# A change to a kernel

A Trainium2 kernel in raw Bass. Each change is traced through the code before it is run; then its result is given, and at the end why.

## The inputs

From the reference program:

~~~python
D_MODEL = 2048
BATCH = 1
SEQ = 256
DEPTH = 1
HEAD_DIM = 128
MIX_HEADS = D_MODEL // HEAD_DIM
FOX_HEADS = MIX_HEADS // 4
SWA_HEADS = MIX_HEADS // 2
SWA_KV_HEADS = SWA_HEADS // 4
GLA_HEADS = MIX_HEADS - FOX_HEADS - SWA_HEADS
GLA_DK = HEAD_DIM // 2
GLA_DV = HEAD_DIM
GLA_GATE_RANK = 16
GLA_TAU = 16.0
GLA_CHUNK = 64
MIX_WIDTH = MIX_HEADS * HEAD_DIM
Q_BLOCK = 128
SWA_WINDOW = 128
NUM_BUCKETS = 32
T5_MAX_DISTANCE = 128
XATTN_HEADS = 4
MEM_LEN = 256
D_FF = ((8 * D_MODEL // 3 + 255) // 256) * 256
CONV_WIDTH = 3
EPS = 1e-6
IN_SPLITS = (FOX_HEADS * HEAD_DIM, FOX_HEADS * HEAD_DIM, FOX_HEADS * HEAD_DIM, FOX_HEADS,
             SWA_HEADS * HEAD_DIM, SWA_KV_HEADS * HEAD_DIM, SWA_KV_HEADS * HEAD_DIM,
             GLA_HEADS * GLA_DK, GLA_HEADS * GLA_DK, GLA_HEADS * GLA_DV, GLA_HEADS * GLA_DV,
             GLA_GATE_RANK)
IN_COLS = sum(IN_SPLITS)
IN_SPLIT_POINTS = tuple(int(v) for v in np.cumsum(IN_SPLITS)[:-1])
def setup_inputs(seed: int = 0) -> dict:
    key = jax.random.key(seed)
    ks = jax.random.split(key, 24)
    nrm = jax.random.normal
    f32 = jnp.float32
    XW = XATTN_HEADS * HEAD_DIM
    return {
        'x': nrm(ks[0], (BATCH, SEQ, D_MODEL), f32),
        'mem': nrm(ks[1], (BATCH, MEM_LEN, D_MODEL), f32),
        'w_in': nrm(ks[2], (DEPTH, D_MODEL, IN_COLS), f32) * D_MODEL ** -0.5,
        'b_fox_f': 3.0 + 0.5 * nrm(ks[3], (DEPTH, FOX_HEADS), f32),
        'swa_sinks': 0.5 * nrm(ks[4], (DEPTH, SWA_HEADS), f32),
        't5_bias': 0.5 * nrm(ks[5], (NUM_BUCKETS, SWA_HEADS), f32),
        'w_gla_gate': nrm(ks[6], (DEPTH, GLA_GATE_RANK, GLA_HEADS * GLA_DK), f32) * GLA_GATE_RANK ** -0.5,
        'b_gla_gate': 0.1 * nrm(ks[7], (DEPTH, GLA_HEADS * GLA_DK), f32),
        'gla_norm': 1.0 + 0.02 * nrm(ks[8], (DEPTH, GLA_DV), f32),
        'w_mix_out': nrm(ks[9], (DEPTH, MIX_WIDTH, D_MODEL), f32) * MIX_WIDTH ** -0.5,
        'norm_mix': 1.0 + 0.02 * nrm(ks[10], (DEPTH, D_MODEL), f32),
        'norm_xattn': 1.0 + 0.02 * nrm(ks[11], (DEPTH, D_MODEL), f32),
        'norm_mem': 1.0 + 0.02 * nrm(ks[12], (DEPTH, D_MODEL), f32),
        'wq_x': nrm(ks[13], (DEPTH, D_MODEL, XW), f32) * D_MODEL ** -0.5,
        'wkv_x': nrm(ks[14], (DEPTH, D_MODEL, 2 * XW), f32) * D_MODEL ** -0.5,
        'wo_x': nrm(ks[15], (DEPTH, XW, D_MODEL), f32) * XW ** -0.5,
        'norm_ffn': 1.0 + 0.02 * nrm(ks[16], (DEPTH, D_MODEL), f32),
        'w_up': nrm(ks[17], (DEPTH, D_MODEL, 2 * D_FF), f32) * D_MODEL ** -0.5,
        'conv_w': nrm(ks[18], (DEPTH, CONV_WIDTH, 2 * D_FF), f32) * CONV_WIDTH ** -0.5,
        'conv_b': 0.02 * nrm(ks[19], (DEPTH, 2 * D_FF), f32),
        'w_down': nrm(ks[20], (DEPTH, D_FF, D_MODEL), f32) * D_FF ** -0.5,
        'final_norm': 1.0 + 0.02 * nrm(ks[21], (D_MODEL,), f32),
    }
def setup_inputs(seed=0):
    import zlib
    import numpy as np
    out = dict(_drawn_inputs(seed))
    spreads = {}
    factors = {'swa_sinks': 7.696,
     'b_gla_gate': 4.257,
     'gla_norm': 8.0,
     'norm_mix': 3.222,
     'norm_xattn': 8.0,
     'norm_mem': 8.0,
     'norm_ffn': 12.187,
     'conv_b': 11.81,
     'final_norm': 7.625}
    for name, (base, spread) in spreads.items():
        noise = np.random.default_rng([zlib.crc32(name.encode()), seed]).standard_normal(out[name].shape)
        drawn = base * np.exp(spread * noise) if base else spread * noise
        out[name] = jnp.asarray(drawn.astype(out[name].dtype))
    for name, factor in factors.items():
        out[name] = (out[name] * factor).astype(out[name].dtype)
    return out
~~~

## The kernel

This version passes the check below. Parts that the changes do not touch are left out, as marked.

~~~python
from contextlib import ExitStack
import numpy as np
import concourse.bass as bass
from concourse import mybir
F32 = mybir.dt.float32
F32R = mybir.dt.float32r
ACT = mybir.ActivationFunctionType
ALU = mybir.AluOpType
AX = mybir.AxisListType
P = 128
D = 2048
T = 256
TT = T // P
KT = D // P
HD = 128
FOX, SWA, SWA_KV, GLA, XH = 4, 8, 2, 4, 4
GLA_DK, GLA_DV, GLA_RANK, CHUNK = 64, 128, 16, 64
NCH = T // CHUNK
D_FF = 5632
FT = D_FF // P
NBUCKET, MAXDIST = 32, 128
# ... lines 22 to 26 left out
RAW = 4
LOOK = 2
# ... lines 29 to 35 left out
FQ, FK, SQ, SK, GQ, GK, GR = 0, 1024, 2048, 4096, 4608, 5120, 5632
FV, SV, GV, MK, MV = 6656, 7680, 8192, 9216, 10240
WORK = 11264
# ... lines 39 to 42 left out
G_MIX, G_X, G_MEM, G_FFN, B_GATE, G_GLA, NPRM = 0, 16, 32, 48, 64, 66, 67
class Unit:
    def __init__(self, kind, w, k0, nk, c0, nc, first, last, dest=0, scale=1.0, xt="a", half=0, tiles=(), ring=None):
        self.kind, self.w, self.k0, self.nk, self.c0, self.nc = kind, w, k0, nk, c0, nc
        self.first, self.last = first, last
        self.dest, self.scale, self.xt = dest, scale, xt
        self.half, self.tiles, self.ring = half, tiles, ring
        self.banks = []
def plan():
    units, jobs = [], {}
    def job(slot, name, arg=None):
        jobs.setdefault(slot, []).append((name, arg))
# ... lines 55 to 64 left out
        for half in range(2):
# ... lines 66 to 78 left out
    tiles = [FQ + T * h for h in range(FOX)] + [SQ + T * h for h in range(SWA)] + [FK + T * h for h in range(GLA)]
    n_mix = len(units)
    wide("w_mix_out", [0, 2, 12, 14, 4, 6, 8, 10], tiles, "a")
    n_mk = len(units)
    cols("wkv_x", 0, 512, MK, 1.0, "b")
    n_wq = len(units)
    cols("wq_x", 0, 512, XQ, SCALE, "a")
    rows("wkv_x", 512, 512, MV, "b")
    n_wo = len(units)
    wide("wo_x", [0, 2], [XQ + T * h for h in range(XH)], "b")
    n_up = len(units)
    group = 0
    for u, x in enumerate(units):
# ... lines 92 to 95 left out
            group += 1
        if x.kind != "wide":
# ... lines 98 to 105 stand in the diff
    job(8, "bias_load")
    for h in range(FOX):
# ... lines 108 to 116 left out
    job(24, "gla_silu")
    job(25, "gla_o")
# ... lines 119 to 133 stand in the diff
    job(out_slot or slot + 3, "head_o", head)
def bucket(n):
    half = NBUCKET // 2
# ... lines 137 to 146 left out
def trunk(nc, x, mem, w_in, b_fox_f, swa_sinks, t5_bias, w_gla_gate, b_gla_gate, gla_norm, w_mix_out,
          norm_mix, norm_xattn, norm_mem, wq_x, wkv_x, wo_x, norm_ffn, w_up, conv_w, conv_b, w_down,
# ... lines 149 to 155 stand in the diff
    GAIN = DOWN0 + 2 * HALF
    assert UP0 % RAW == 0 and DOWN0 % RAW == 0 and HALF % RAW == 2
    ctx = ExitStack()
    with ctx:
        def sb(name, shape, dt=F32):
            return ctx.enter_context(nc.sbuf_tensor("sb_" + name, shape, dt))
        def sem(name):
            return ctx.enter_context(nc.semaphore(name))
# ... lines 164 to 166 left out
        xt = {"a": sb("xt_a", [P, KT, 2 * T], F32R), "b": sb("xt_b", [P, KT, 2 * T], F32R)}
        h = sb("h", [P, TT, D])
        work = sb("work", [P, WORK])
        att = sb("att", [P, 2560])
        low = sb("low", [P, 2, 2, T])
        ident = sb("ident", [P, P])
        prm = sb("prm", [P, NPRM])
        conv = sb("conv", [P, 4, 2 * FT])
        fox_mask = sb("fox_mask", [P, 3 * P])
        ones = sb("ones", [P, T])
        sumsq = sb("sumsq", [P, TT, 4])
        meansq = sb("meansq", [P, 8])
# ... lines 179 to 187 left out
        ps = ctx.enter_context(nc.psum_tensor("ps", [P, 8, 512], F32))
        bias_dram = nc.dram_tensor("bias_rows", [SWA, P * P], F32, kind="Internal").ap()
# ... lines 190 to 197 left out
        probs = att[:, 0:1536].rearrange("p (r n) -> p r n", r=3)
        probs_t = att[:, 1536:2560].rearrange("p (r n) -> p r n", r=2)
        rows_prm = att[0:NPRM, 0:P]
        rows_conv = att[0:2 * FT, P:P + 512].rearrange("p (a b) -> p a b", a=4)
        t5_sb = att[0:NBUCKET, 640:640 + SWA]
        onehot_sb = att[0:NBUCKET, 656:656 + P]
        bias_row = att[0:SWA, 784:784 + P]
# ... lines 205 to 229 left out
        raw_in = [sem(f"raw_in{i}") for i in range(RAW)]
        hi_done = sem("hi_done")
        lo_done = sem("lo_done")
        sub_used = sem("sub_used")
        stat_hi = sem("stat_hi")
        stat_lo = sem("stat_lo")
        bank_full = {b: sem(f"bank_full{b}") for b in range(4, 8)}
        low_ready = sem("low_ready")
# ... lines 238 to 243 stand in the diff
        dve_step = sem("dve_step")
        act_step = sem("act_step")
        prm_ready = sem("prm_ready")
        bias_out = sem("bias_out")
        bias_in = sem("bias_in")
        bias_done = sem("bias_done")
        stats_a = sem("stats_a")
        stats_d = sem("stats_d")
        h_added = sem("h_added")
        meansq_ready = sem("meansq_ready")
        rstd_ready = sem("rstd_ready")
        xn_a = sem("xn_a")
        xn_d = sem("xn_d")
        xt_hi = sem("xt_hi")
        xt_ready = sem("xt_ready")
        scored = sem("scored")
        exped = sem("exped")
        normed = sem("normed")
        pt_ready = sem("pt_ready")
        o_ready = sem("o_ready")
        gate_nat_ready = sem("gate_nat_ready")
# ... lines 265 to 270 left out
        gla_done = sem("gla_done")
        u_ready = sem("u_ready")
# ... lines 273 to 280 left out
        wides = [u for u, w in enumerate(units) if w.kind == "wide"]
        groups = [u for u, w in enumerate(units) if w.last and w.kind != "wide"]
        cols_groups = [u for u in groups if units[u].kind == "cols"]
# ... lines 284 to 296 stand in the diff
        def take(key, b, semaphore, count):
            free[key, b] = reader.get(b)
            reader[b] = (semaphore, count)
            if b >= 4:
                fills[b] += 1
                full[key, b] = fills[b]
# ... lines 303 to 305 left out
        chunk0 = {}
        for u, w in enumerate(units):
# ... lines 308 to 315 left out
            elif w.first:
                last = next(v for v in range(u, len(units)) if units[v].last)
                for b in w.banks:
# ... lines 319 to 330 stand in the diff
                    take(name, 7, gate_t_ready, 2)
                elif name == "gla_z":
# ... lines 333 to 340 left out
                elif name == "gla_out":
                    take(name, 6, gla_d, 7)
                    take(name, 7, gla_d, 7)
                elif name == "gla_o":
# ... lines 345 to 363 stand in the diff
                v = wk(FV, TT, 512)[:, :, HD * i:HD * i + HD]
                return FQ + T * i, FK + T * i, v, PROJ["fq"] - 1 + i // 2, PROJ["fv"]
# ... lines 366 to 371 left out
        XN_AT = [NTMP, MTMP, NTMP, NTMP]
        GAIN_ROW = [G_MIX, G_MEM, G_X, G_FFN]
# ... lines 374 to 386 stand in the diff
            (onehot_sb, t5_onehot),
            (sinks[:], bass.AP(tensor=swa_sinks.tensor, offset=0, ap=[[0, P], [1, SWA]])),
            (b_fox[:], bass.AP(tensor=b_fox_f.tensor, offset=0, ap=[[1, FOX], [1, 1]])),
            (gla_w, w_gla_gate[0]),
            (gate_w_in[:, :, 0:FOX],
             weights["w_in"].rearrange("(k p) c -> p k c", p=P)[:, :, WIN["ff"]:WIN["ff"] + FOX]),
# ... lines 393 to 399 stand in the diff
            def load(j, c, src):
                if c >= RAW:
                    sp.wait_ge(lo_done, 8 * j + (2 * c - 2 * RAW + 2))
                i = c % RAW
                sp.dma_start(raw[:, i, :].rearrange("p (k n) -> p k n", k=src.shape[1]), src).then_inc(raw_in[i], 16)
# ... lines 405 to 407 left out
            def down_source(i, half):
                wt = weights["w_down"].rearrange("(k p) c -> p k c", p=P)
# ... lines 410 to 420 stand in the diff
            with sp.Fori(0, HALF // 4) as j:
                for i in range(4):
# ... lines 423 to 495 left out
        def _(act):
            n = [0]
            def step(ins):
                n[0] += 1
                ins.then_inc(act_step, 1)
# ... lines 501 to 509 stand in the diff
            def norm_rows(k, c):
                A(work[:, XN_AT[k] + 512 * c:XN_AT[k] + 512 * c + 512],
                  norm_source(k, 0)[:, 512 * c:512 * c + 512], scale=rstd[:, 0:1]).then_inc(xn_a, 1)
            def norm_hi(k, m):
                b = 4 + m % 4
                act.wait_ge(bank_full[b], full[("norm_t", k, m), b])
                for i in range(2):
                    kk = 2 * m + i
# ... lines 518 to 525 stand in the diff
            act.wait_ge(rstd_ready, 1)
# ... lines 527 to 547 stand in the diff
                act.wait_ge(stats_a, nth - 1)
                for i in range(4):
                    c, t = i // TT, i % TT
                    col = 1024 * half + 512 * c
                    act.wait_ge(h_added, base + i + 1)
# ... lines 553 to 556 left out
            def do(name, arg):
                if name == "evac_cols":
                    w, g = units[arg], cols_groups.index(arg)
                    act.wait_ge(sub_used, 2 * arg + 2)
                    if g >= 2:
                        act.wait_ge(proj_done, groups.index(cols_groups[g - 2]) + 1)
# ... lines 563 to 578 stand in the diff
                    act.dma_start(bias_m[:, :, 1, :], src).then_inc(bias_in, 16)
                elif name == "gates_t":
                    act.wait_ge(gate_t_ready, 3)
                    step(A(f_e, f_e, ACT.Exp))
                    A(f_e, f_e, ACT.Ln, bias=1.0).then_inc(gate_a, 1)
                elif name == "head_s":
                    kind, i, a = arg
# ... lines 586 to 592 stand in the diff
                    A(probs[:, r, w0:w1], src[:, w0:w1], ACT.Exp, bias=negmax[:, r, 1:2],
# ... lines 594 to 604 stand in the diff
                    act.wait_ge(bank_full[b], full[(name, a), b])
                    q = head_sources(arg)[0]
                    A(work[:, q:q + T], ps[:, b, 0:T]).then_inc(o_ready, 1)
# ... lines 608 to 627 left out
                elif name == "gla_silu":
                    act.wait_ge(proj_done, PROJ["gr"])
# ... lines 630 to 651 stand in the diff
                    act.wait_ge(sub_used, 8 * j + (2 * c + s - 3))
                    A(xt["b"][:, (2 * c + s) % 4, 0:T], act_t[:, bass.ds(j * (8 * T) + (k + s) * T, T)]).then_inc(stat_hi, 1)
# ... lines 654 to 692 left out
        def _(pe):
            n_stat = [0]
            def mm(out_, a, b, start, stop):
                return nc.tensor.matmul(out_, a, b, start=start, stop=stop, skip_group_check=True)
            def wait_bank(key, b):
                if free[key, b]:
                    pe.wait_ge(*free[key, b])
# ... lines 700 to 735 left out
            def do_unit(u):
# ... lines 737 to 741 left out
                for s in range(2):
# ... lines 743 to 750 left out
                    k0 = w.k0 + nk * s
# ... lines 752 to 757 left out
            def transpose_rows(k, m):
                b = 4 + m % 4
                pe.wait_ge(xn_a, 4 * k + m // 2 + 1)
                pe.wait_ge(xn_d, 4 * k + m // 2 + 1)
                wait_bank(("norm_t", k, m), b)
                for i in range(2):
                    for t in range(TT):
                        at = XN_AT[k] + D * t + P * (2 * m + i)
# ... lines 766 to 777 stand in the diff
                        for k in range(KT):
                            for part in range(2):
                                at = T * part + P * t
                                ins = mm(ps[:, 7, 20 * t:20 * t + 20], xt["a"][:, k, at:at + P].bitcast(F32),
                                         gate_w_in[:, k, :], k == 0 and part == 0, k == KT - 1 and part == 1)
                    ins.then_inc(bank_full[7], 1)
                elif name == "gates_t":
                    pe.wait_ge(gate_nat_ready, 1)
                    for t in range(TT):
                        nc.tensor.transpose(ps[0:FOX, 7, P * t:P * t + P], gate_nat[:, t, 0:FOX], ident[:])
                        ins = nc.tensor.transpose(ps[0:GLA_RANK, 7, T + P * t:T + P * t + P],
                                                  gate_nat[:, t, FOX:20], ident[:])
                    ins.then_inc(bank_full[7], 1)
                elif name == "head_s":
                    kind, i, a = arg
                    q, k, _, need, _ = head_sources(arg)
# ... lines 794 to 818 stand in the diff
                    pe.wait_ge(pt_ready, a + 1)
# ... lines 820 to 866 left out
                elif name == "gla_out":
# ... lines 868 to 870 left out
                    for t, b in ((0, 6), (1, 7)):
                        wait_bank(name, b)
                        for c in (2 * t, 2 * t + 1):
                            half = 64 * (c % 2)
# ... lines 875 to 881 left out
                elif name == "gla_o":
                    pe.wait_ge(gla_d, 8)
                    for b in (6, 7):
                        wait_bank(name, b)
                        for i in range(2):
                            hh = 2 * (b - 6) + i
                            for t in range(TT):
# ... lines 889 to 902 stand in the diff
                do_unit(u)
                for name, arg in jobs.get(u, []):
# ... lines 905 to 922 left out
            def down(j, x, n, first=False, last=False):
                for i in range(n):
                    for s in range(2):
                        pe.wait_ge(lo_done, 8 * j + (2 * (DOWN0 + x + i) + s + 1))
# ... lines 927 to 940 stand in the diff
            down(HALF // 4 - 1, HALF + HALF % 4, 4, last=True)
        @block.vector
        def _(dve):
            V = nc.vector
            n = [0]
            def step(ins):
# ... lines 947 to 954 stand in the diff
            def norm_rows(k, c):
                at = XN_AT[k] + D + 512 * c
                V.tensor_scalar(work[:, at:at + 512], norm_source(k, 1)[:, 512 * c:512 * c + 512], rstd[:, 1:2],
                                None, ALU.mult).then_inc(xn_d, 1)
            def norm_lo(k, m):
                b, X = 4 + m % 4, XT_OF[k]
                dve.wait_ge(xt_hi, 8 * k + m + 1)
                for i in range(2):
                    kk = 2 * m + i
                    ins = V.scalar_tensor_tensor(X[:, kk, T:2 * T], ps[:, b, T * i:T * i + T],
                                                 prm[:, GAIN_ROW[k] + kk:GAIN_ROW[k] + kk + 1],
                                                 X[:, kk, 0:T].bitcast(F32), ALU.mult, ALU.subtract)
                ins.then_inc(xt_ready, 1)
            def mean_squares(n_norm):
# ... lines 969 to 980 stand in the diff
                                   scalar=0.0, op0=ALU.mult, op1=ALU.add, accum_out=sumsq[:, 1, 0:1]).then_inc(stats_d, 1)
            dve.wait_ge(stats_d, 1)
            dve.wait_ge(stats_a, 1)
            V.tensor_scalar(meansq[:, 0:TT], sumsq[:, :, 0], 1.0 / D, None, ALU.mult).then_inc(meansq_ready, 1)
            dve.wait_ge(rstd_ready, 1)
            for c in range(4):
# ... lines 987 to 1005 stand in the diff
                    b = w.banks[0]
                    dve.wait_ge(low_ready, g + 1)
                    V.scalar_tensor_tensor(wk(w.dest, 2, T), ps[:, b:b + 2, 0:T], w.scale, low[:, g % 2, :, :],
                                           ALU.mult, ALU.add).then_inc(proj_done, 1)
                elif name == "evac_rows":
                    w = units[arg]
                    b = w.banks[0]
# ... lines 1013 to 1030 stand in the diff
                elif name == "gates_t":
                    dve.wait_ge(bank_full[7], full[name, 7])
                    V.tensor_copy(glr_t, ps[0:GLA_RANK, 7, T:2 * T]).then_inc(gate_t_ready, 1)
                    V.tensor_scalar(f_z, ps[0:FOX, 7, 0:T], b_fox[:], None, ALU.add).then_inc(gate_t_ready, 1)
# ... lines 1035 to 1044 left out
                        ins = V.tensor_scalar(c_sel[:, i, :], f_z, sel[:, i, 0:1], None, ALU.mult)
                    ins.then_inc(fox_ready, 1)
# ... lines 1047 to 1059 stand in the diff
                        dve.wait_ge(bias_done, 2)
                        V.tensor_tensor(probs[:, r, 0:T], ps[:, 4, 0:T], bias_m[:, i, :, :].rearrange("p m k -> p (m k)"),
# ... lines 1062 to 1146 left out
                elif name == "gla_o":
                    dve.wait_ge(gla_a, 6)
                    for b in (6, 7):
                        dve.wait_ge(bank_full[b], full[name, b])
                        at = 512 * (b - 6)
# ... lines 1152 to 1169 stand in the diff
                    X = xt["b"][:, (2 * c + s) % 4, :]
                    V.tensor_tensor(X[:, T:2 * T], act_t[:, bass.ds(j * (8 * T) + (k + s) * T, T)],
                                    X[:, 0:T].bitcast(F32), ALU.subtract).then_inc(stat_lo, 1)
# ... lines 1173 to 1206 left out
            with dve.Fori(0, HALF // 4) as j:
                down(j, LOOK)
# ... lines 1209 to 1218 stand in the diff
            for c in range(4):
                for t in range(TT):
                    y = h[:, t, 512 * c:512 * c + 512]
                    V.scalar_tensor_tensor(y, y, rstd[:, t:t + 1], raw[:, GAIN % RAW, 512 * c:512 * c + 512],
                                           ALU.mult, ALU.mult).then_inc(out_ready, 1)
# ... lines 1224 to 1239 left out
~~~

## The check

Each version is built for the chip and then run in the instruction-level simulator with its race detector on. The run must end, and the outputs must be finite and agree with the reference within bounds. A version can fail by a data race, a semaphore race, a deadlock, NaN or inf, wrong values, a read of memory that it has not written, or a refusal by the build. The simulator fills memory that was never written with NaN and refuses most reads of bytes that still belong to an earlier tile.

## Change 1, to the kernel above

~~~diff
--- before.py
+++ after.py
@@ -98,8 +98,10 @@
             x.banks = [2 * pair, 2 * pair + 1]
         if x.last:
             job(u, "evac_" + x.kind, u)
+    job(1, "mem_rows")
+    job(2, "tables")
     for c in range(4):
-        job(c, "mem_norm", c)
+        job(2 + c, "norm_t", (1, 2 * c, 2 * c + 2))
     job(4, "gates_in")
     job(6, "gates_t")
     job(7, "fox_gates")
@@ -119,15 +121,20 @@
     for h in range(SWA):
         heads(job, ("swa", h, FOX + h), n_mix - 6 + h)
     job(n_mix + 15, "norm", 2)
-    job(n_mix + 17, "norm_t", 2)
-    for h, slot in enumerate((n_wq + 2, n_wq + 3, n_wq + 4, n_wq + 4)):
+    job(n_mix + 17, "norm_t", (2, 0, 4))
+    job(n_mix + 18, "norm_t", (2, 4, 8))
+    for h, slot in enumerate((n_wq + 2, n_wq + 2, n_wq + 4, n_wq + 4)):
         heads(job, ("x", h, FOX + SWA + h), slot, n_wo - 1)
     job(n_up - 1, "norm", 3)
-    job(n_up - 1, "norm_t", 3)
+    job(n_up - 1, "norm_t", (3, 0, 8))
     stages = ["head_o", "head_t", "head_n", "head_s"]
     for some in jobs.values():
         some.sort(key=lambda x: 0 if x[0].startswith("evac") else 1 + stages.index(x[0]) if x[0] in stages else 9)
-    return units, jobs, n_mix, n_up
+    early = {}
+    for u, some in jobs.items():
+        early[u] = [x for x in some if u in (n_wo - 1, n_up - 1) or x[0] in ("evac_cols", "evac_rows")]
+    late = {u: [x for x in some if x not in early[u]] for u, some in jobs.items()}
+    return units, jobs, early, late, n_mix, n_wo, n_up
 def heads(job, head, slot, out_slot=None):
     for i, stage in enumerate(("head_s", "head_n", "head_t")):
         job(slot + i, stage, head)
@@ -149,7 +156,7 @@
           final_norm, t5_onehot, out):
     weights = {"w_in": w_in[0], "w_mix_out": w_mix_out[0], "wkv_x": wkv_x[0], "wq_x": wq_x[0], "wo_x": wo_x[0],
                "w_up": w_up[0], "w_down": w_down[0]}
-    units, jobs, N_MIX, UP0 = plan()
+    units, jobs, early, late, N_MIX, WO0, UP0 = plan()
     UP_ITERS = FT // 2
     DOWN0 = UP0 + 4 * UP_ITERS
     HALF = FT // 2
@@ -238,6 +245,7 @@
         proj_done = sem("proj_done")
         x_in = [sem(f"x_in{t}") for t in range(TT)]
         mem_in = sem("mem_in")
+        prm_in = sem("prm_in")
         small_in = sem("small_in")
         c_ready = sem("c_ready")
         pool_step = sem("pool_step")
@@ -284,13 +292,17 @@
         n_proj, n_low = len(groups), len(cols_groups)
         PROJ = {"fv": 3, "fq": 5, "gk": 6, "gq": 7, "gv": 8, "gr": 10, "sv": 12, "sq": 16, "xq": 20, "mv": 21}
         assert n_proj == PROJ["mv"]
-        reader = {4: (prm_ready, 2), 5: (prm_ready, 3)}
+        reader = {4: (prm_ready, 1)}
         free = {}
         full = {}
         fills = {b: 0 for b in range(4, 8)}
-        fills[4] = fills[5] = 1
+        fills[4] = 1
+        def score_bank(head):
+            return 7 if head[0] == "x" and head[1] % 2 else 4
+        def probs_bank(head):
+            return 6 if head[0] == "x" and head[1] % 2 else 5
         def out_bank(head):
-            return 6 + head[1] % 2 if head[0] == "x" else 6
+            return 7 if head[0] == "x" and head[1] % 2 else 6
         def head_probs_t(head):
             kind, i, a = head
             return wk(NTMP + 2 * T * i, 2 * T) if kind == "x" else probs_t[:, a % 2, :]
@@ -319,12 +331,12 @@
                     free["unit", u, b] = reader.get(b)
                     reader[b] = (proj_done, groups.index(last) + 1)
             for name, arg in jobs.get(u, []):
-                if name == "mem_norm":
-                    for m in (2 * arg, 2 * arg + 1):
-                        take(("norm_t", 1, m), 4 + m % 4, xt_ready, 8 + m + 1)
-                elif name == "norm_t":
-                    for m in range(8):
-                        take((name, arg, m), 4 + m % 4, xt_ready, 8 * arg + m + 1)
+                if name == "norm_t":
+                    for m in range(arg[1], arg[2]):
+                        take((name, arg[0], m), 4 + m % 4, xt_ready, 8 * arg[0] + m + 1)
+                elif name == "tables":
+                    take(name, 4, prm_ready, 2)
+                    take(name, 5, prm_ready, 3)
                 elif name == "gates_in":
                     take(name, 7, gate_nat_ready, 1)
                 elif name == "gates_t":
@@ -345,19 +357,18 @@
                     take(name, 6, gla_done, 1)
                     take(name, 7, gla_done, 1)
                 elif name == "head_s":
-                    take((name, arg[2]), 4, exped if arg[0] == "x" else scored, arg[2] + 1)
+                    take((name, arg[2]), score_bank(arg), exped if arg[0] == "x" else scored, arg[2] + 1)
                 elif name == "head_t":
-                    take((name, arg[2]), 5, pt_ready, arg[2] + 1)
+                    take((name, arg[2]), probs_bank(arg), pt_ready, arg[2] + 1)
                 elif name == "head_o":
                     take((name, arg[2]), out_bank(arg), o_ready, arg[2] + 1)
         down_free = {b: reader[b] for b in range(4, 8)}
         up_free = {b: reader[b] for b in range(4)}
         DOWN_CHUNK0 = chunks
         def stationary_of(u):
-            for v in (u + LOOK, u + 1):
-                if v < len(units) and units[v].kind == "wide" and (v == u + 1) == (units[v].w == "wo_x"):
-                    return v
-            return None
+            if u == WO0 - 1:
+                return [WO0, WO0 + 1]
+            return [v for v in [u + LOOK] if v < len(units) and units[v].kind == "wide" and v != WO0]
         def head_sources(head):
             kind, i, _ = head
             if kind == "fox":
@@ -374,13 +385,15 @@
         XT_OF = [xt["a"], xt["b"], xt["a"], xt["a"]]
         def norm_source(k, t):
             return work[:, MTMP + D * t:MTMP + D * t + D] if k == 1 else h[:, t, :]
-        small_loads = (
+        prm_loads = (
             (rows_prm[G_MIX:G_MIX + 16], norm_mix[0].rearrange("(k p) -> k p", p=P)),
             (rows_prm[G_X:G_X + 16], norm_xattn[0].rearrange("(k p) -> k p", p=P)),
             (rows_prm[G_MEM:G_MEM + 16], norm_mem[0].rearrange("(k p) -> k p", p=P)),
             (rows_prm[G_FFN:G_FFN + 16], norm_ffn[0].rearrange("(k p) -> k p", p=P)),
             (rows_prm[B_GATE:B_GATE + 2], b_gla_gate[0].rearrange("(k p) -> k p", p=P)),
             (rows_prm[G_GLA:G_GLA + 1], gla_norm),
+        )
+        small_loads = (
             (rows_conv[:, 0:3, :], conv_w[0].rearrange("j (k p) -> k j p", p=P)),
             (rows_conv[:, 3, :], conv_b[0].rearrange("(k p) -> k p", p=P)),
             (t5_sb, t5_bias),
@@ -393,7 +406,7 @@
             (gate_w_in[:, :, FOX:20],
              weights["w_in"].rearrange("(k p) c -> p k c", p=P)[:, :, WIN["glr"]:WIN["glr"] + GLA_RANK]),
         )
-        N_SMALL = len(small_loads)
+        N_PRM, N_SMALL = len(prm_loads), len(small_loads)
         block = ctx.enter_context(nc.Block())
         @block.sync
         def _(sp):
@@ -410,11 +423,15 @@
                 return wt[:, bass.ds(i * 2, 2), 1024 * half:1024 * half + 1024]
             for t in range(TT):
                 sp.dma_start(h[:, t, :], x[0, P * t:P * t + P, :]).then_inc(x_in[t], 16)
+            sp.wait_ge(prm_in, 16 * N_PRM)
             for u, w in enumerate(units):
                 wt = weights[w.w].rearrange("(k p) c -> p k c", p=P)
                 load(0, u, wt[:, w.k0:w.k0 + w.nk, w.c0:w.c0 + w.nc])
                 if u == 1:
                     sp.dma_start(wk(MTMP, TT, D), mem[0].rearrange("(t p) d -> p t d", p=P)).then_inc(mem_in, 16)
+                if u == 2:
+                    for dst, src in small_loads:
+                        sp.dma_start(dst, src).then_inc(small_in, 16)
             with sp.Fori(0, UP_ITERS) as j:
                 for i in range(4):
                     load(j, UP0 + i, up_source(j, i))
@@ -501,9 +518,10 @@
                 act.wait_ge(act_step, n[0])
             def A(out_, in_, f=ACT.Copy, **kw):
                 return nc.scalar.activation(out_, in_, f, **kw)
-            def split_hi(j, c):
-                act.wait_ge(raw_in[c % RAW], 16 * j + 16 * (c // RAW + 1))
-                for s in range(2):
+            def split_hi(j, c, subs=(0, 1)):
+                if 0 in subs:
+                    act.wait_ge(raw_in[c % RAW], 16 * j + 16 * (c // RAW + 1))
+                for s in subs:
                     if 2 * c + s >= 4:
                         act.wait_ge(sub_used, 8 * j + (2 * c + s - 3))
                     A(wt_hi[:, (2 * c + s) % 4, :], raw[:, c % RAW, SUB * s:SUB * s + SUB]).then_inc(hi_done, 1)
@@ -518,8 +536,8 @@
                     ins = A(XT_OF[k][:, kk, 0:T], ps[:, b, T * i:T * i + T],
                             scale=prm[:, GAIN_ROW[k] + kk:GAIN_ROW[k] + kk + 1])
                 ins.then_inc(xt_hi, 1)
-            for dst, src in small_loads:
-                act.dma_start(dst, src).then_inc(small_in, 16)
+            for dst, src in prm_loads:
+                act.dma_start(dst, src).then_inc(prm_in, 16)
             nc.scalar.preload_act_table_set("natural_log_exp_and_others")
             act.wait_ge(x_in[0], 16)
             A(work[:, NTMP:NTMP + D], h[:, 0, :], ACT.Square, accum_out=sumsq[:, 0, 0:1]).then_inc(stats_a, 1)
@@ -527,21 +545,10 @@
             for c in range(4):
                 norm_rows(0, c)
             split_hi(0, 0)
-            act.wait_ge(prm_ready, 3)
+            act.wait_ge(prm_ready, 1)
             for m in range(8):
                 norm_hi(0, m)
             split_hi(0, 1)
-            act.wait_ge(mem_in, 16)
-            for t in range(TT):
-                A(xt["b"][:, 4 * t:4 * t + 4, :].rearrange("p a b -> p (a b)"), norm_source(1, t),
-                  ACT.Square, accum_out=sumsq[:, t, 1:2]).then_inc(stats_a, 1)
-            act.wait_ge(rstd_ready, 2)
-            act.wait_ge(stats_a, 3)
-            for c in range(4):
-                norm_rows(1, c)
-            repeated = bass.AP(tensor=bias_row.tensor, offset=bias_row.offset,
-                               ap=[list(bias_row.ap[0]), [0, P], [1, P]])
-            act.dma_start(bias_dram.rearrange("h (r y) -> h r y", y=P), repeated).then_inc(bias_out, 16)
             def wide_squares(base, half, nth):
                 if half == 0 and nth > 4:
                     act.wait_ge(meansq_ready, (nth + 2) // 2)
@@ -563,16 +570,27 @@
                     A(low[:, g % 2, :, :], ps[:, w.banks[0]:w.banks[0] + 2, T:2 * T], scale=w.scale).then_inc(low_ready, 1)
                 elif name == "evac_wide":
                     wide_squares(chunk0[arg], units[arg].half, 4 + sorted(chunk0).index(arg))
-                elif name == "mem_norm":
-                    for m in (2 * arg, 2 * arg + 1):
-                        norm_hi(1, m)
+                elif name == "mem_rows":
+                    act.wait_ge(mem_in, 16)
+                    for t in range(TT):
+                        A(xt["b"][:, 4 * t:4 * t + 4, :].rearrange("p a b -> p (a b)"), norm_source(1, t),
+                          ACT.Square, accum_out=sumsq[:, t, 1:2]).then_inc(stats_a, 1)
+                    act.wait_ge(rstd_ready, 2)
+                    act.wait_ge(stats_a, 3)
+                    for c in range(4):
+                        norm_rows(1, c)
+                elif name == "tables":
+                    act.wait_ge(prm_ready, 2)
+                    repeated = bass.AP(tensor=bias_row.tensor, offset=bias_row.offset,
+                                       ap=[list(bias_row.ap[0]), [0, P], [1, P]])
+                    act.dma_start(bias_dram.rearrange("h (r y) -> h r y", y=P), repeated).then_inc(bias_out, 16)
                 elif name == "norm":
                     act.wait_ge(rstd_ready, arg + 2)
                     for c in range(4):
                         norm_rows(arg, c)
                 elif name == "norm_t":
-                    for m in range(8):
-                        norm_hi(arg, m)
+                    for m in range(arg[1], arg[2]):
+                        norm_hi(arg[0], m)
                 elif name == "bias_load":
                     act.wait_ge(bias_out, 16)
                     src = bass.AP(tensor=bias_dram.tensor, offset=0, ap=[[P - 1, P], [P * P, SWA], [1, P]])
@@ -586,7 +604,7 @@
                     r = a % 3
                     act.wait_ge(scored, a + 1)
                     w0, w1 = (T, 2 * T) if kind == "x" else (P, 3 * P)
-                    src = ps[:, 4, :] if kind == "x" else probs[:, r, :]
+                    src = ps[:, score_bank(arg), :] if kind == "x" else probs[:, r, :]
                     if kind == "swa":
                         A(sink_e[:, r, :], negmax[:, r, :], ACT.Exp, bias=sinks[:, i:i + 1])
                     A(probs[:, r, 0:w0], src[:, 0:w0], ACT.Exp, bias=negmax[:, r, 0:1], accum_out=den[:, r, 0:1])
@@ -594,11 +612,12 @@
                       accum_out=den[:, r, 1:2]).then_inc(exped, 1)
                 elif name == "head_t":
                     kind, i, a = arg
-                    act.wait_ge(bank_full[5], full[(name, a), 5])
+                    b = probs_bank(arg)
+                    act.wait_ge(bank_full[b], full[(name, a), b])
                     if a >= 2 and kind != "x":
                         act.wait_ge(bank_full[6], full[("head_o", a - 2), 6])
                     w = 2 * T if kind == "x" else 3 * P
-                    A(head_probs_t(arg)[:, 0:w], ps[:, 5, 0:w]).then_inc(pt_ready, 1)
+                    A(head_probs_t(arg)[:, 0:w], ps[:, b, 0:w]).then_inc(pt_ready, 1)
                 elif name == "head_o":
                     kind, i, a = arg
                     b = out_bank(arg)
@@ -630,22 +649,30 @@
                     nc.scalar.preload_act_table(ACT.Silu)
                     A(wk(GR, 1024), wk(GR, 1024), ACT.Silu).then_inc(gla_a, 1)
                     nc.scalar.preload_act_table_set("natural_log_exp_and_others")
+            def stationary_hi(v):
+                w = units[v]
+                for s in range(2):
+                    k = 2 * wides.index(v) + s
+                    tile = w.k0 + s
+                    if w.w == "w_mix_out" and tile >= FOX + SWA:
+                        act.wait_ge(gla_done, 1)
+                    else:
+                        act.wait_ge(o_ready, tile + 1 + (FOX + SWA if w.w == "wo_x" else 0))
+                    act.wait_ge(sub_used, 2 * v + s - 3)
+                    A(xt[w.ring][:, k % 4, 0:T], work[:, w.tiles[tile]:w.tiles[tile] + T]).then_inc(stat_hi, 1)
             for u in range(len(units)):
-                split_hi(0, u + LOOK)
-                for name, arg in jobs.get(u, []):
+                split_hi(0, u + LOOK, [0])
+                for name, arg in early.get(u, []):
                     do(name, arg)
-                v = stationary_of(u)
-                if v:
-                    w = units[v]
-                    for s in range(2):
-                        k = 2 * wides.index(v) + s
-                        tile = w.k0 + s
-                        if w.w == "w_mix_out" and tile >= FOX + SWA:
-                            act.wait_ge(gla_done, 1)
-                        else:
-                            act.wait_ge(o_ready, tile + 1 + (FOX + SWA if w.w == "wo_x" else 0))
-                        act.wait_ge(sub_used, 2 * v + s - 3)
-                        A(xt[w.ring][:, k % 4, 0:T], work[:, w.tiles[tile]:w.tiles[tile] + T]).then_inc(stat_hi, 1)
+                if u == WO0 - 1:
+                    for v in stationary_of(u):
+                        stationary_hi(v)
+                split_hi(0, u + LOOK, [1])
+                if u != WO0 - 1:
+                    for v in stationary_of(u):
+                        stationary_hi(v)
+                for name, arg in late.get(u, []):
+                    do(name, arg)
             nc.scalar.preload_act_table(ACT.Silu)
             def down_stat(j, c, k):
                 for s in range(2):
@@ -766,12 +793,18 @@
                         ins = nc.tensor.transpose(ps[:, b, T * i + P * t:T * i + P * t + P], work[:, at:at + P], ident[:])
                 ins.then_inc(bank_full[b], 1)
             def do(name, arg):
-                if name == "mem_norm":
-                    for m in (2 * arg, 2 * arg + 1):
-                        transpose_rows(1, m)
-                elif name == "norm_t":
-                    for m in range(8):
-                        transpose_rows(arg, m)
+                if name == "norm_t":
+                    for m in range(arg[1], arg[2]):
+                        transpose_rows(arg[0], m)
+                elif name == "tables":
+                    pe.wait_ge(small_in, 16 * N_SMALL)
+                    wait_bank(name, 4)
+                    mm(ps[0:SWA, 4, 0:P], t5_sb, onehot_sb, True, True).then_inc(bank_full[4], 1)
+                    wait_bank(name, 5)
+                    for i in range(4):
+                        ins = nc.tensor.transpose(ps[:, 5, 2 * FT * i:2 * FT * i + 2 * FT], rows_conv[:, i, :],
+                                                  ident[0:2 * FT, 0:2 * FT])
+                    ins.then_inc(bank_full[5], 1)
                 elif name == "gates_in":
                     wait_bank(name, 7)
                     for t in range(TT):
@@ -794,25 +827,27 @@
                     pe.wait_ge(proj_done, need)
                     if kind == "fox":
                         pe.wait_ge(fox_ready, 1)
-                    wait_bank((name, a), 4)
+                    b = score_bank(arg)
+                    wait_bank((name, a), b)
                     for qb, o, w in ((0, 0, T), (1, T, T)) if kind == "x" else ((0, 0, P), (1, P, T)):
-                        dst = ps[:, 4, o:o + w]
+                        dst = ps[:, b, o:o + w]
                         ins = mm(dst, work[:, q + P * qb:q + P * qb + P], work[:, k:k + w], True, kind != "fox")
                         if kind == "fox":
                             mm(dst, c_sel[:, i, P * qb:P * qb + P], ones[0:FOX, 0:w], False, False)
                             ins = mm(dst, sel[:, i, :], neg_c[:, 0:w], False, True)
-                    ins.then_inc(bank_full[4], 1)
+                    ins.then_inc(bank_full[b], 1)
                 elif name == "head_t":
                     kind, i, a = arg
                     pe.wait_ge(normed, a + 1)
-                    wait_bank((name, a), 5)
+                    b = probs_bank(arg)
+                    wait_bank((name, a), b)
                     if kind == "x":
                         moves = [(T * qb + P * kb, T * kb + P * qb) for qb in range(2) for kb in range(2)]
                     else:
                         moves = [(P * c, P * c) for c in range(3)]
                     for src, dst in moves:
-                        ins = nc.tensor.transpose(ps[:, 5, dst:dst + P], probs[:, a % 3, src:src + P], ident[:])
-                    ins.then_inc(bank_full[5], 1)
+                        ins = nc.tensor.transpose(ps[:, b, dst:dst + P], probs[:, a % 3, src:src + P], ident[:])
+                    ins.then_inc(bank_full[b], 1)
                 elif name == "head_o":
                     kind, i, a = arg
                     _, _, v, _, need = head_sources(arg)
@@ -889,14 +924,9 @@
                                 ins = nc.tensor.transpose(ps[:, b, T * i + P * t:T * i + P * t + P],
                                                           g_o[:, t, P * hh:P * hh + P], ident[:])
                         ins.then_inc(bank_full[b], 1)
-            pe.wait_ge(small_in, 16 * N_SMALL)
+            pe.wait_ge(prm_in, 16 * N_PRM)
             pe.wait_ge(c_ready, 1)
-            nc.tensor.transpose(ps[:, 4, 0:NPRM], rows_prm, ident[0:NPRM, 0:NPRM])
-            mm(ps[0:SWA, 4, P:2 * P], t5_sb, onehot_sb, True, True).then_inc(bank_full[4], 1)
-            for i in range(4):
-                ins = nc.tensor.transpose(ps[:, 5, 2 * FT * i:2 * FT * i + 2 * FT], rows_conv[:, i, :],
-                                          ident[0:2 * FT, 0:2 * FT])
-            ins.then_inc(bank_full[5], 1)
+            nc.tensor.transpose(ps[:, 4, 0:NPRM], rows_prm, ident[0:NPRM, 0:NPRM]).then_inc(bank_full[4], 1)
             for m in range(8):
                 transpose_rows(0, m)
             for u in range(len(units)):
@@ -927,14 +957,14 @@
                         pe.wait_ge(stat_lo, 8 * j + (STAT0 + 2 * (x + i) + s + 1))
                         slot = (2 * (x + i) + s) % 4
                         wide_sub(slot, slot, first and i == 0 and s == 0, last and i == n - 1 and s == 1,
-                                 4 * (x // HALF), xt["b"])
-            pe.wait_ge(u_ready, 2 + 2 * UP_ITERS)
+                                 4 * (1 - x // HALF), xt["b"])
+            for b in range(4, 8):
+                pe.wait_ge(*down_free[b])
             down(0, 0, 4, first=True)
             with pe.Fori(1, HALF // 4) as j:
                 down(j, 0, 4)
             down(0, 4 * (HALF // 4), HALF % 4, last=True)
-            for b in range(4, 8):
-                pe.wait_ge(*down_free[b])
+            pe.wait_ge(u_ready, 2 + 2 * UP_ITERS)
             down(0, HALF, HALF % 4, first=True)
             with pe.Fori(0, HALF // 4 - 1) as j:
                 down(j, HALF + HALF % 4, 4)
@@ -947,8 +977,8 @@
                 n[0] += 1
                 ins.then_inc(dve_step, 1)
                 dve.wait_ge(dve_step, n[0])
-            def split_lo(j, c):
-                for s in range(2):
+            def split_lo(j, c, subs=(0, 1)):
+                for s in subs:
                     dve.wait_ge(hi_done, 8 * j + (2 * c + s + 1))
                     V.tensor_tensor(wt_lo[:, (2 * c + s) % 4, :], raw[:, c % RAW, SUB * s:SUB * s + SUB],
                                     wt_hi[:, (2 * c + s) % 4, :].bitcast(F32), ALU.subtract).then_inc(lo_done, 1)
@@ -969,12 +999,12 @@
                 step(V.tensor_reduce(meansq[:, 0:TT], sumsq[:], AX.X, ALU.add))
                 V.tensor_scalar(meansq[:, 0:TT], meansq[:, 0:TT], 1.0 / D, None, ALU.mult).then_inc(meansq_ready, 1)
                 dve.wait_ge(rstd_ready, n_norm + 1)
-            def wide_add(base, half, subs):
+            def wide_add(bank, half, subs):
                 dve.wait_ge(sub_used, subs)
                 for i in range(4):
                     c, t = i // TT, i % TT
                     col = 1024 * half + 512 * c
-                    V.tensor_tensor(h[:, t, col:col + 512], h[:, t, col:col + 512], ps[:, 4 * half + i, :],
+                    V.tensor_tensor(h[:, t, col:col + 512], h[:, t, col:col + 512], ps[:, bank + i, :],
                                     ALU.add).then_inc(h_added, 1)
             dve.wait_ge(x_in[1], 16)
             V.tensor_tensor_reduce(out=work[:, NTMP + D:NTMP + 2 * D], in0=h[:, 1, :], in1=h[:, 1, :], scale=1.0,
@@ -987,19 +1017,10 @@
                 norm_rows(0, c)
             dve.wait_ge(bank_full[4], 1)
             V.tensor_copy(prm[:], ps[:, 4, 0:NPRM]).then_inc(prm_ready, 1)
-            V.tensor_copy(bias_row, ps[0:SWA, 4, P:2 * P]).then_inc(prm_ready, 1)
-            dve.wait_ge(bank_full[5], 1)
-            V.tensor_copy(conv[:].rearrange("p a b -> p (a b)"), ps[:, 5, 0:8 * FT]).then_inc(prm_ready, 1)
             split_lo(0, 0)
             for m in range(8):
                 norm_lo(0, m)
             split_lo(0, 1)
-            dve.wait_ge(stats_a, 3)
-            V.tensor_scalar(meansq[:, 0:TT], sumsq[:, :, 1], 1.0 / D, None, ALU.mult).then_inc(meansq_ready, 1)
-            dve.wait_ge(rstd_ready, 2)
-            for c in range(4):
-                norm_rows(1, c)
-            dve.wait_ge(small_in, 16 * N_SMALL)
             def do(name, arg):
                 if name == "evac_cols":
                     w, g = units[arg], cols_groups.index(arg)
@@ -1013,18 +1034,27 @@
                     dve.wait_ge(sub_used, 2 * arg + 2)
                     V.tensor_copy(wk(w.dest, TT, w.nc), ps[:, b:b + 2, 0:w.nc]).then_inc(proj_done, 1)
                 elif name == "evac_wide":
-                    wide_add(chunk0[arg], units[arg].half, 2 * arg + 2)
-                elif name == "mem_norm":
-                    for m in (2 * arg, 2 * arg + 1):
-                        norm_lo(1, m)
+                    wide_add(units[arg].banks[0], units[arg].half, 2 * arg + 2)
+                elif name == "mem_rows":
+                    dve.wait_ge(stats_a, 3)
+                    V.tensor_scalar(meansq[:, 0:TT], sumsq[:, :, 1], 1.0 / D, None, ALU.mult).then_inc(meansq_ready, 1)
+                    dve.wait_ge(rstd_ready, 2)
+                    for c in range(4):
+                        norm_rows(1, c)
+                elif name == "tables":
+                    dve.wait_ge(small_in, 16 * N_SMALL)
+                    dve.wait_ge(bank_full[4], full[name, 4])
+                    V.tensor_copy(bias_row, ps[0:SWA, 4, 0:P]).then_inc(prm_ready, 1)
+                    dve.wait_ge(bank_full[5], full[name, 5])
+                    V.tensor_copy(conv[:].rearrange("p a b -> p (a b)"), ps[:, 5, 0:8 * FT]).then_inc(prm_ready, 1)
                 elif name == "norm":
                     dve.wait_ge(stats_a, 2 * arg + 1)
                     mean_squares(arg + 1)
                     for c in range(4):
                         norm_rows(arg, c)
                 elif name == "norm_t":
-                    for m in range(8):
-                        norm_lo(arg, m)
+                    for m in range(arg[1], arg[2]):
+                        norm_lo(arg[0], m)
                 elif name == "gates_in":
                     dve.wait_ge(bank_full[7], full[name, 7])
                     V.tensor_copy(gate_nat, ps[:, 7, 0:40].rearrange("p (t n) -> p t n", t=TT)).then_inc(gate_nat_ready, 1)
@@ -1047,13 +1077,15 @@
                 elif name == "head_s":
                     kind, i, a = arg
                     r = a % 3
-                    dve.wait_ge(bank_full[4], full[(name, a), 4])
+                    b = score_bank(arg)
+                    dve.wait_ge(bank_full[b], full[(name, a), b])
                     if a == 0:
                         dve.wait_ge(bias_out, 16)
                     if a >= 3:
-                        dve.wait_ge(bank_full[5], full[("head_t", a - 3), 5])
+                        b = 6 if a - 3 == FOX + SWA + 1 else 5
+                        dve.wait_ge(bank_full[b], full[("head_t", a - 3), b])
                     w0, w1 = (T, 2 * T) if kind == "x" else (P, 3 * P)
-                    src = ps[:, 4, :] if kind == "x" else probs[:, r, :]
+                    src = ps[:, score_bank(arg), :] if kind == "x" else probs[:, r, :]
                     if kind == "fox":
                         step(V.tensor_tensor(probs[:, r, 0:w1], ps[:, 4, 0:w1], fox_mask[:], ALU.add))
                     if kind == "swa":
@@ -1152,18 +1184,26 @@
                         ins = V.scalar_tensor_tensor(wk(FK + at, 512), ps[:, b, :], prm[:, G_GLA:G_GLA + 1],
                                                      wk(GR + at, 512), ALU.mult, ALU.mult)
                     ins.then_inc(gla_done, 1)
+            def stationary_lo(v):
+                w = units[v]
+                for s in range(2):
+                    k, at = 2 * wides.index(v) + s, w.tiles[w.k0 + s]
+                    dve.wait_ge(stat_hi, k + 1)
+                    V.tensor_tensor(xt[w.ring][:, k % 4, T:2 * T], work[:, at:at + T],
+                                    xt[w.ring][:, k % 4, 0:T].bitcast(F32), ALU.subtract).then_inc(stat_lo, 1)
             for u in range(len(units)):
-                split_lo(0, u + LOOK)
-                for name, arg in jobs.get(u, []):
+                split_lo(0, u + LOOK, [0])
+                for name, arg in early.get(u, []):
                     do(name, arg)
-                v = stationary_of(u)
-                if v:
-                    w = units[v]
-                    for s in range(2):
-                        k, at = 2 * wides.index(v) + s, w.tiles[w.k0 + s]
-                        dve.wait_ge(stat_hi, k + 1)
-                        V.tensor_tensor(xt[w.ring][:, k % 4, T:2 * T], work[:, at:at + T],
-                                        xt[w.ring][:, k % 4, 0:T].bitcast(F32), ALU.subtract).then_inc(stat_lo, 1)
+                if u == WO0 - 1:
+                    for v in stationary_of(u):
+                        stationary_lo(v)
+                split_lo(0, u + LOOK, [1])
+                if u != WO0 - 1:
+                    for v in stationary_of(u):
+                        stationary_lo(v)
+                for name, arg in late.get(u, []):
+                    do(name, arg)
             def down_stat(j, c, k):
                 for s in range(2):
                     dve.wait_ge(stat_hi, 8 * j + (STAT0 + 2 * (c - DOWN0) + s + 1))
@@ -1209,10 +1249,10 @@
             for i in range(LOOK):
                 split_lo(0, DOWN0 + HALF + i)
                 down_stat(0, DOWN0 + HALF + i, 2 * i)
-            wide_add(DOWN_CHUNK0, 0, 2 * (DOWN0 + HALF))
+            wide_add(4, 0, 2 * (DOWN0 + HALF))
             with dve.Fori(0, HALF // 4) as j:
                 down(j, HALF + LOOK)
-            wide_add(DOWN_CHUNK0 + 4, 1, 2 * (DOWN0 + 2 * HALF))
+            wide_add(0, 1, 2 * (DOWN0 + 2 * HALF))
             dve.wait_ge(stats_a, 9)
             mean_squares(5)
             dve.wait_ge(raw_in[GAIN % RAW], 16 * (GAIN // RAW + 1))
~~~

### Trace

**Step 1. Inventory, in diff order.**
- `plan`: `mem_norm` (slots 0-3) becomes `mem_rows` (1), `tables` (2) and `norm_t (1, 2c, 2c+2)` (2-5). Norm 2 transposes split over two slots, x head 1 moves a slot earlier, and jobs divide into `early`/`late`.
- Banks: the `reader`/`fills` seeds change; `score_bank`, `probs_bank` and `out_bank` use 7/6/7 for odd x heads.
- `stationary_of` returns lists, with WO0 and WO0+1 at slot WO0-1.
- Loads: `prm_loads` on ACT with `prm_in`; `small_loads` on SP after unit 2.
- ACT and DVE: prologue work becomes jobs, and the two subs of a split are parted.
- PE: conv/T5 table work moves to `tables`; down halves swap banks (4-7 first, then 0-3).
- DVE: `wide_add` takes a bank.

**Step 2. Loads.** `prm_in` totals 16*6 = 96; PE and SP each wait for the full count. Rows 4*16+2+1 = 67 = NPRM, so the first transpose reads only written rows. `small_in` is waited on at its full total by PE and DVE in `tables`. The PE read of `gate_w_in` (slot 4) follows that wait. ACT reads `sinks` after `prm_ready` 2, which DVE raises after its own `small_in` wait. SP issues these loads after unit 2's weights; a `lo_done` wait starts only at c = 4, so no `lo_done` wait blocks them.

**Step 3. Removed `prm_ready` 3 waits.** ACT now waits for 1 before `norm_hi(0)`, which covers `prm`. Is `conv` ordered before the up phase? `take("tables", 5, prm_ready, 3)` makes PE's next fill of bank 5, `norm_t (1, m=1)`, wait for 3, and ACT then waits on that `bank_full[5]`. Ordered through PE.

**Step 4. Fill counts.** Bank 4 starts with one fill (prm) and `fills[4] = 1`. Bank 5 starts at zero with no earlier reader. `tables` then takes 4 and 5 with one increment each, on PE in the same job order. Slot 2 lists `tables` before `norm_t`, and the stable sort keeps that. Slot 4 is `norm_t` m=4,5 (banks 4,5), then `gates_in` (bank 7). At slot 5, m=7 on bank 7 waits for `gate_nat_ready` 1. That wait is met by DVE at slot 4.

**Step 5. mem_rows.** ACT squares raise `stats_a` to 3; DVE waits for 3, writes `meansq`, and both wait for `rstd_ready` 2. DVE's in-place writes to MTMP+D follow `stats_a` 3, hence both reads by ACT. ACT's earlier `rstd` reads precede its squares. PE has no branch for `mem_rows` and does nothing.
Does mem data now live too long? The groups are FK (units 0-3) and FV (4-7), since `PROJ["fv"]` is 3. No projection evacuation falls in slots 4 or 5. `gate_nat` is written at slot 4, and its address is left out; no printed line puts it in MTMP.

**Step 6. att reuse.** `bias_row`, `rows_conv` and `t5_sb` overlap `probs`. DVE head_s a=0 waits for `bias_out` 16, and has already passed `bank_full[5]` of `tables`, so PE's reads are complete. Closed by `dve.wait_ge(bias_out, 16)`.

**Step 7. Split halves.** For unit u+2, sub 0 waits for `sub_used` 2u+1 and sub 1 for 2u+2. PE unit u needs splits made at slot u-2, so neither wait is circular. Evacuations at slot u wait for 2u+2, also independent of unit u+2. `hi_done` and `lo_done` still rise in sub order; SP reloads only after both subs' `lo_done`.

**Step 8. Stationaries now precede late jobs. Can ACT wait on its own later `head_o`?** SWA h has its output at slot n_mix-3+h. Tiles 4,5 are loaded at n_mix+2 (outputs n_mix-3, n_mix-2); 8,9 at n_mix+4 (last n_mix+2); 10,11 at n_mix+5 (last n_mix+4). Each output slot is earlier. GLA tiles load from slot n_mix, well after `gla_o` at 25.
For x heads, outputs at WO0-1 are all in `early`, ahead of stationaries. The largest ring wait there is 2(WO0+1)+1-3 = 2*WO0, met by unit WO0-1. Ring slots k=32..35 map to 0..3 in xt_b; ACT has already waited on PE's head outputs, issued after that unit. Then u=WO0 gives WO0+2 and u=WO0+1 gives WO0+3, with none repeated or missed.

**Step 9. Slot UP0-1.** All jobs are early, including norm 3. Sub 1 of UP0+1 is delayed past them, but PE's transposes wait for `xn_a`/`xn_d` and their banks, not for that sub; UP0 was split one slot before. No cycle.

**Step 10. x heads.** Head 1 needs queries from group 19, finished at n_wq+1, before slot n_wq+2. a=12 uses banks 4/5, a=13 uses 7/6, a=14 4/5, a=15 7/6. a=15's score waits for `exped` 14, raised by ACT at n_wq+2. Its probs slot 0 belonged to a=12; DVE waits on `head_t` 12 in bank 5, and the 6-branch needs a=16, so every key exists. In slot n_wq+4 `head_t` sorts before `head_s`. Outputs: bank 6 frees on `pt_ready` 16, bank 7 on `exped` 16, then `o_ready` 13 and 14. DVE and ACT reads of a score bank are ordered by `scored`, so those two do not collide.

**Step 11. Norm 2.** `norm_t (2,4,8)` ends at n_mix+18; `wq_x` starts at n_mix+20. The xt_a ring is last used by n_mix+15, which PE runs before those transposes.

**Step 12. Down banks.** With HALF=22, x//22 is 0 for x=0 and 20, and 1 for 22 and 24. The first half therefore uses 4-7 and the second 0-3. The first waits on `down_free` 4-7 (norm 3, `xt_ready`). The second waits for `u_ready` 2+2*UP_ITERS, previously the guard on banks 0-3. DVE matches: `wide_add(4, 0, ...)`, then `wide_add(0, 1, ...)`. The Trainium skill says two engines on one bank and quadrant collide; here up evacuation and the first down half use different banks. The scratch of `wide_squares` is left out.

**Step 13. evac_wide.** `units[arg].banks[0]` replaces 4*half. The assignment is left out, but the passing code read 4*half for these units, consistent with it.

**Step 14. Weighing.** No fault follows from the printed lines. The riskiest new access is the down matmul into banks 4-7 before up evacuation ends, closed by `pe.wait_ge(*down_free[b])`. The residual doubt is the unseen address of `gate_nat` and the scratch of `wide_squares`. The forecast is a pass.

Verdict before the run: it passes the check (chance of passing: 82 in 100).

### Result

The version failed with a data race.

~~~text
PsumBankConflict: PSUM bank conflict (core 0): PE WRITE(ps) and the earlier Activation READ(ps) both use PSUM bank 7, partitions 0-31, and nothing orders them: the earlier instruction is Activation instruction #68 and engine PE is only synchronized with Activation instructions through #62.
Prior Instruction I-582 : ACT Activation out=[dt.float32r@sb_xt_b_set+7680:[[8192, 128], [1, 256]]] in=[dt.float32@ps_set+3840:[[4096, 128], [1, 256]], 0, dt.float32@sb_prm_set+47:[[67, 128], [1, 1]], 0] func=ActivationFunctionType.Copy  update:S[xt_hi]++1
Current Instruction I-2188 :  PE Matmult wait:S[gate_nat_ready]>=1 out=[dt.float32@ps_set+3584:[[4096, 4], [1, 128]]] in=[dt.float32@sb_ident_set:[[128, 128], [1, 128]], dt.float32@sb_work_set+6400:[[11264, 128], [1, 4]]] start_tensor_calc=True stop_tensor_calc=True is_transpose=True tile_size=(128, 32) tile_position=(0, 0) 
~~~

## Trying a fix

The message's prior access is ACT's second read for `norm_hi(1, 7)`: 3840 = 7*512 + 256 is bank 7, 7680 = 15*512 is kk 15, and 47 = G_MEM + 15. The current one is PE's first transpose of `gates_t` at 3584, waiting only for `gate_nat_ready` 1. The change's `job(2 + c, "norm_t", (1, 2 * c, 2 * c + 2))` moves m=7 from slot 3 to slot 5, between `gates_in` (slot 4) and `gates_t` (slot 6), so bank 7's last reader is no longer the `gate_nat` copy. `take` already records `xt_ready` 8+7+1 = 16 as the condition, but PE's `gates_t` never calls `wait_bank`. The repair must apply it there, which keeps the new slots. The other printed PE fills in `do` affected by the move call `wait_bank`.

~~~diff
--- before.py
+++ after.py
@@ -817,4 +817,5 @@
                 elif name == "gates_t":
                     pe.wait_ge(gate_nat_ready, 1)
+                    wait_bank(name, 7)
                     for t in range(TT):
                         nc.tensor.transpose(ps[0:FOX, 7, P * t:P * t + P], gate_nat[:, t, 0:FOX], ident[:])
~~~

`xt_ready` 16 comes from DVE's `norm_lo(1, 7)` after it waited for `xt_hi` 16, so it orders both ACT's and DVE's reads of bank 7 before the transposes. Both engines reach it at slot 5 without needing PE's slot 6, so no cycle arises, and no count changes. The remaining risk is a later fault that this one hid, in left-out bank users, reused `work` ranges or the scratch of `wide_squares`. A pass is likelier than not. Chance of passing: 80 in 100.

The patched version passed the check.

The run confirms that the reported pair is ordered and that no later fault in left-out lines stopped the check; the patched version was not run on a chip. The patch cures the fault: `gates_t` on PE now waits for `xt_ready` 16, which covers both readers of bank 7. It keeps every part of the change and gives up the overlap of those transposes with that evacuation. The printed code shows no other place to mend.

## Why change 1 failed

The rule is that a PE fill of a bank has to be ordered after every reader, in a quadrant it writes, of the fill just before it, here by its own wait or by one that covers it. Before the change that fill was `gates_in`, whose own `wait_bank(name, 7)` waited for `xt_ready` 16, and `gates_t` followed with no other fill between, so `gate_nat_ready` 1 was enough. DVE raises it at slot 4, before the fill now made at slot 5, so it orders nothing about that fill's readers.

On a chip the race is real. The Trainium skill's PSUM page says an overlap in one bank and quadrant raises `PSUM_COLLISION`; whether these overlap in time is not run.

The trace in hindsight. Step 4 stopped short, though what it states holds. It placed m=7 on bank 7 at slot 5, noted that it "waits for `gate_nat_ready` 1", saw that wait met, and stopped. It never took the next fill of the bank, `gates_t` at slot 6. It silently assumed that each `take` has a matching `wait_bank` on PE.

The printed PE branch shows otherwise: `elif name == "gates_t":` is followed by `pe.wait_ge(gate_nat_ready, 1)` and then directly by the transposes, while `gates_in`, just above, does call `wait_bank(name, 7)`. The very semaphore that released m=7's fill was the only one guarding the fill after it, so it could not cover m=7's readers.

Step 14 therefore named the wrong riskiest access, and its "No fault follows from the printed lines" is false. The patched version passed with only the missing wait added.

To carry over. When a job that fills a PSUM bank moves to another slot, list every fill of that bank in the new order and check that each PE fill is really ordered after all readers of the previous fill, by a wait in its branch or an earlier one, and not only that the bookkeeping records it.
